# A change to a kernel

A Trainium2 kernel in Tile. Each change is traced through the code before it is run; then its result is given, and at the end why.

## The inputs

From the reference program:

~~~python
D_MODEL = 2048
BATCH = 1
SEQ = 256
DEPTH = 1
CHUNK = 64
GLA_HEADS = 4
GLA_DK = D_MODEL // 2 // GLA_HEADS
GLA_DV = D_MODEL // GLA_HEADS
GLA_RANK = 16
GLA_TAU = 16.0
GMLP_BLOCK = 128
GMLP_GROUPS = 4
GMLP_DG = D_MODEL // GMLP_GROUPS
D_FF = ((8 * D_MODEL + 3 * 256 - 1) // (3 * 256)) * 256
PLE_DIM = 256
ALPHA = (2 * DEPTH) ** 0.25
BETA = (8 * DEPTH) ** -0.25
LN_EPS = 1e-5
SPLIT_SIZES = (
    GLA_HEADS * GLA_DK,
    GLA_HEADS * GLA_DK,
    GLA_HEADS * GLA_DV,
    GLA_HEADS * GLA_DV,
    GLA_HEADS * GLA_RANK,
    D_MODEL,
    D_MODEL,
    D_MODEL,
    D_MODEL,
)
D_IN = sum(SPLIT_SIZES)
kernel_name = "hybrid_gla_gmlp_deepnorm_block"
_first_inputs = setup_inputs
_narrow_inputs = setup_inputs
~~~

The reference program's inputs, by name, type and shape:

~~~text
x: float32 [1, 256, 2048]
p: float32 [1, 1, 256, 256]
ln0_g: float32 [2048]
ln0_b: float32 [2048]
w_in: float32 [1, 2048, 14400]
b_in: float32 [1, 14400]
w_f2: float32 [1, 4, 16, 256]
b_f2: float32 [1, 4, 256]
gla_norm_g: float32 [1, 4, 512]
gmlp_ln_g: float32 [1, 4, 512]
gmlp_ln_b: float32 [1, 4, 512]
w_s: float32 [1, 4, 128, 128]
b_s: float32 [1, 4, 128]
w_o: float32 [1, 2048, 2048]
ln1_g: float32 [1, 2048]
ln1_b: float32 [1, 2048]
w_gu: float32 [1, 2048, 11264]
w_down: float32 [1, 5632, 2048]
w_pg: float32 [1, 2048, 2048]
b_pg: float32 [1, 2048]
w_pu: float32 [1, 256, 2048]
ln2_g: float32 [1, 2048]
ln2_b: float32 [1, 2048]
~~~

## The kernel

This version passes the check below. Parts that the changes do not touch are left out, as marked.

~~~python
from collections import deque
from contextlib import ExitStack
import concourse.bass as bass
import concourse.tile as tile
from concourse import mybir
from concourse.masks import make_identity
from concourse._compat import with_exitstack
F32 = mybir.dt.float32
F32R = mybir.dt.float32r
AF = mybir.ActivationFunctionType
ALU = mybir.AluOpType
P = 128
D = 2048
S = 256
NT = S // P
KT = D // P
CH = 64
NCH = S // CH
H = 4
DK = 256
DV = 512
R = 16
DFF = 5632
CB = 512
XC = 1024
KC = 2
S_V, S_IN, S_U0, S_GA, S_WO, S_PG, S_FF, S_DN = 2, 2, 0, 2, 2, 0, 3, 1
SOON = 150
NSLOT = 22
NT2 = 7
ET = mybir.EngineType
ALPHA = 2.0 ** 0.25
EPS = 1e-5
TAU = 16.0
C_Q, C_K, C_V, C_OG, C_FG, C_U, C_Z, C_GA, C_GB = (
    0, 1024, 2048, 4096, 6144, 6208, 8256, 10304, 12352)
@with_exitstack
def block_kernel(ctx: ExitStack, tc: tile.TileContext, x, p, ln0_g, ln0_b, w_in, b_in, w_f2, b_f2,
                 gla_norm_g, gmlp_ln_g, gmlp_ln_b, w_s, b_s, w_o, ln1_g, ln1_b, w_gu, w_down,
                 w_pg, b_pg, w_pu, ln2_g, ln2_b, out):
    nc = tc.nc
    ctx.enter_context(tc.manual_schedule(engines={ET.SP, ET.Pool}))
    x, out = x[0], out[0]
    p, w_in, b_in, w_f2, b_f2 = p[0, 0], w_in[0], b_in[0], w_f2[0], b_f2[0]
    gla_g = gla_norm_g[0].rearrange("h v -> (h v)")
    gm_g = gmlp_ln_g[0].rearrange("h v -> (h v)")
# ... lines 47 to 50 left out
    const = ctx.enter_context(tc.tile_pool(name="const", bufs=1))
    big = ctx.enter_context(tc.tile_pool(name="big", bufs=NSLOT))
    tmp = ctx.enter_context(tc.tile_pool(name="tmp", bufs=4))
    sm = ctx.enter_context(tc.tile_pool(name="sm", bufs=4))
    pacc = ctx.enter_context(tc.tile_pool(name="pacc", bufs=5, space=bass.MemoryType.PSUM))
    paux = ctx.enter_context(tc.tile_pool(name="paux", bufs=3, space=bass.MemoryType.PSUM))
    def slot(name, dt=F32):
        return big.tile([P, 2048], dt, tag="big", name=name)
    def t2(name):
        return tmp.tile([P, CB], F32, tag="t2", name=name, bufs=NT2)
    def tr(name):
        return tmp.tile([P, CB], F32R, tag="t2", name=name, bufs=NT2)
    def aux(name):
        return paux.tile([P, 512], F32, tag="aux", name=name)
    def acc(name):
        return pacc.tile([P, CB], F32, tag="acc", name=name)
    class Feat:
        def __init__(self, name, per=8, lo_apart=True):
            self.name, self.per, self.tiles = name, per, {}
        def _tile(self, i):
            if i not in self.tiles:
                if self.per == 8:
                    self.tiles[i] = (slot(f"{self.name}h{i}", F32R), slot(f"{self.name}l{i}", F32R))
                else:
                    b = slot(f"{self.name}{i}", F32R)
                    self.tiles[i] = (b[:, :1024], b[:, 1024:])
            return self.tiles[i]
        def at(self, k, a=0, b=S, n=1):
            o = (k % self.per) * S
            return tuple(x[:, o + a:o + b] for x in self._tile(k // self.per))
        def group(self, k, n):
            o = (k % self.per) * S
            return tuple(x[:, o:o + n * S].rearrange("p (k s) -> p k s", s=S)
                         for x in self._tile(k // self.per))
    rows_t = {}
    def rowvec(key, src, c0, b):
        k = key, b // 2
        if k not in rows_t:
            rows_t[k] = tmp.tile([P, 2 * CB], F32, tag="bc", name=f"{key}{b // 2}", bufs=2)
            o = c0 + b // 2 * 2 * CB
            nc.sync.dma_start(rows_t[k], src[o:o + 2 * CB].partition_broadcast(P))
        return rows_t[k][:, b % 2 * CB:(b % 2 + 1) * CB]
    def row2(name, srcs, i, b):
        k = name, b // 2
        if k not in rows_t:
            rows_t[k] = slot(f"{name}r{b // 2}")
            for j, src in enumerate(srcs):
                o = b // 2 * 1024
                nc.sync.dma_start(rows_t[k][:, j * 1024:(j + 1) * 1024],
                                  src[o:o + 1024].partition_broadcast(P))
        return rows_t[k][:, i * 1024 + b % 2 * CB:i * 1024 + (b % 2 + 1) * CB]
# ... lines 102 to 106 left out
    ident = const.tile([P, P], F32, name="ident")
    make_identity(nc, ident)
    mhalf = const.tile([P, 4], F32, name="mhalf")
    nc.vector.memset(mhalf, -0.5)
    warm = const.tile([P, 4], F32, name="warm")
    nc.scalar.activation(warm, mhalf, AF.Copy)
    ROW = {}
    cols = {}
    def load_rows(name, parts):
        rows = const.tile([P, P], F32, name=f"{name}_rows")
        nc.gpsimd.memset(rows, 0.0)
        cols[name] = const.tile([P, P], F32, name=f"{name}_cols")
        r0 = 0
        for key, src in parts:
            n = src.shape[0] // P
            eng = nc.scalar if name == "rows1" else nc.sync
            eng.dma_start(rows[r0:r0 + n, :], src.rearrange("(t q) -> t q", q=P))
            ROW[key] = (name, r0)
            r0 += n
        return rows
    ROWS1 = [("ln0g", ln0_g), ("ln0b", ln0_b)]
    ROWS2 = [("bqk", b_in[0:2048]), ("bf2", b_f2.rearrange("h d -> (h d)")), ("ln1g", ln1_g),
             ("ln1b", ln1_b), ("bs", b_s.rearrange("g i -> (g i)")), ("bfg", b_in[C_FG:C_FG + P])]
    rows1 = load_rows("rows1", ROWS1)
    def col(key, i, n=P):
        name, r0 = ROW[key]
        return cols[name][:n, r0 + i:r0 + i + 1]
    steps = []
    halves = []
    G = {}
    jobs = deque()
    state = {"load": 0, "split": 0, "use": 0, "raw": 0, "hl": 0}
    limit = {"raw": 3, "hl": 4}
    pair_open = {}
    pending = []
    def flush():
        while pending:
            pending.pop()()
    def run_jobs(n):
        with tc.high_priority(offset=SOON):
            while n > 0 and jobs:
                jobs.popleft()()
                n -= 1
    class Raw:
        def __init__(self):
            self.tile, self.left, self.name = None, 0, f"raw{len(halves)}"
    def add_half(raw, q, src, nk, ncol):
        halves.append((raw, q, src, nk, ncol))
        return len(halves)
    def add_step(split, use, need, free_raw=(), free_hl=None, hl=1):
        steps.append({"split": split, "use": use, "need": need, "free_raw": free_raw, "hl": hl,
                      "free_hl": 0, "out": None})
        i = len(steps) - 1
        if hl and free_hl is None:
            steps[i]["free_hl"] += 1
        return i
    def add_chunk(src, nk, ncol, consume, free_hl=None):
        if pair_open:
            raw, q = pair_open.pop("x"), 1
        else:
            raw, q = Raw(), 0
            pair_open["x"] = raw
        need = add_half(raw, q, src, nk, ncol)
        n = nk * ncol
        def split():
            return cut(raw.tile[:, q * 1024:q * 1024 + n], f"w{need}", n)
        return add_step(split, lambda w: consume(w[:, :n], w[:, 1024:1024 + n]), need,
                        (raw,) if q else (), free_hl)
    def cut(src, name, n=1024):
        w = slot(f"{name}_s", F32R)
        hi, lo = w[:, :n], w[:, 1024:1024 + n]
        if len(src.shape) == 3:
            hi, lo = (x.rearrange("p (a c) -> p a c", a=src.shape[1]) for x in (hi, lo))
        nc.scalar.activation(hi, src, AF.Copy)
        nc.vector.tensor_tensor(out=lo, in0=src, in1=hi.bitcast(F32), op=ALU.subtract)
        return w
    def load_one():
        raw, q, src, nk, ncol = halves[state["load"]]
        if raw.tile is None:
            raw.tile = slot(raw.name)
            state["raw"] += 1
        nc.sync.dma_start(raw.tile[:, q * 1024:q * 1024 + nk * ncol].rearrange(
            "p (k c) -> p k c", k=nk), src)
        state["load"] += 1
    def load_ready():
        return state["load"] < len(halves) and (
            halves[state["load"]][0].tile is not None or state["raw"] < limit["raw"])
    def split_one():
        st = steps[state["split"]]
        while state["load"] < st["need"]:
            load_one()
        st["out"] = st["split"]()
        state["hl"] += st["hl"]
        state["raw"] -= len(st["free_raw"])
        state["split"] += 1
    def split_ready():
        return state["split"] < len(steps) and (
            state["hl"] + steps[state["split"]]["hl"] <= limit["hl"])
    def ahead(nload, nsplit):
        while state["load"] < min(nload, len(halves)):
            load_one()
        while state["split"] < min(nsplit, len(steps)):
            split_one()
    pre = {}
    def before(c, fn):
        pre.setdefault(c, []).append(fn)
    def later(n, fn):
        before(state["use"] + n, fn)
    def consume(c):
        assert c == state["use"] and c < state["split"], (c, state)
        st = steps[c]
        st["use"](st["out"])
        state["hl"] -= st["free_hl"]
        state["use"] = c + 1
    def pump(upto=None):
        end = len(steps) if upto is None else upto
        while state["use"] < end:
# ... lines 224 to 237 left out
            run_jobs(2 if len(jobs) > 2 else 1)
    def wcols(w, c0, n=CB):
        return w[:, c0:c0 + n].rearrange("(kt p) c -> p kt c", p=P)
    def mm3(ps, xh, xl, wh, wl, start, stop, **kw):
        nc.tensor.matmul(ps, lhsT=xh, rhs=wh, start=start, stop=False, **kw)
        nc.tensor.matmul(ps, lhsT=xl, rhs=wh, start=False, stop=False, **kw)
        nc.tensor.matmul(ps, lhsT=xh, rhs=wl, start=False, stop=stop, **kw)
    def token_block(src, nk, xT, evac, name, held=None, halves=False):
        flush()
        st = {"w": {}}
        nchunk = (nk + KC - 1) // KC
        h0_, h1_ = held or (0, 0)
        def one(i, n, t, c0=0, c1=CB, ps=None):
            hi, lo = st["w"][i]
            ps = st["ps"][t] if ps is None else ps
            x = xT() if callable(xT) else xT
            for k in range(n):
                kk = i * KC + k
                xh, xl = x.at(kk, t * P, (t + 1) * P)
                mm3(ps[:, c0:c1], xh, xl, hi[:, k * CB + c0:k * CB + c1],
                    lo[:, k * CB + c0:k * CB + c1], kk == 0, kk == nk - 1)
        def size(i):
            return min(KC, nk - i * KC)
        def mk(i):
            def consume(hi, lo):
                if i == 0:
                    st["ps"] = [acc(f"{name}_{t}") for t in range(NT)]
                st["w"][i] = (hi, lo)
                keep = h0_ <= i < h1_
                final = i == nchunk - 1
                one(i, size(i), 0)
                if final:
                    if keep:
                        evac(0, st["ps"][0])
                    else:
                        jobs.append(lambda: evac(0, st["ps"][0]))
                if not keep:
                    one(i, size(i), 1)
                elif i == h1_ - 1 and halves:
                    for j in range(2):
                        ps = st["ps"][1] if j == 0 else acc(f"{name}_1b")
                        for ii in range(h0_, h1_):
                            one(ii, size(ii), 1, j * 256, (j + 1) * 256, ps)
                        evac(1, ps, half=j)
                elif i == h1_ - 1:
                    for ii in range(h0_, h1_):
                        one(ii, size(ii), 1)
                if final and not halves:
                    jobs.append(lambda: evac(1, st["ps"][1]))
            return consume
        for i in range(nchunk):
            keep = h0_ <= i < h1_
            n = add_chunk(src[:, i * KC:i * KC + size(i), :], size(i), CB, mk(i),
                          keep if keep else None)
            if keep and i == h1_ - 1:
                steps[n]["free_hl"] += h1_ - h0_
    def sums(xT, s, name):
        full = slot(f"{name}_full")
        per = xT.per
        for k in range(0, 2 * s, per):
            n = min(per, 2 * s - k)
            h, l = xT.group(k, n)
            nc.vector.tensor_tensor(out=full[:, k * S:(k + n) * S].rearrange("p (k s) -> p k s", s=S),
                                    in0=h.bitcast(F32), in1=l.bitcast(F32), op=ALU.add)
        v = full[:, :2 * s * S].rearrange("p (k o t m) -> p k o t m", o=2, t=2, m=P)
        a11, a12, a21, a22 = v[:, :, 0, 0], v[:, :, 1, 0], v[:, :, 0, 1], v[:, :, 1, 1]
        n = 4 * s * P
        f = slot(f"{name}_f")
        q = f[:, :n].rearrange("p (i k m) -> p i k m", i=4, m=P)
        nc.vector.scalar_tensor_tensor(out=q[:, 0], in0=a21, scalar=-1.0, in1=a22, op0=ALU.mult,
                                       op1=ALU.subtract)
        nc.vector.scalar_tensor_tensor(out=q[:, 1], in0=q[:, 0], scalar=-1.0, in1=a11, op0=ALU.mult,
                                       op1=ALU.subtract)
        nc.vector.tensor_tensor(out=q[:, 2], in0=a11, in1=a21, op=ALU.subtract)
        nc.vector.tensor_tensor(out=q[:, 3], in0=a12, in1=q[:, 1], op=ALU.subtract)
        if 2 * n <= 2048:
            w = slot(f"{name}_s", F32R)
            hi, lo = w[:, :n], w[:, 1024:1024 + n]
        else:
            hi, lo = slot(f"{name}_sh", F32R)[:, :n], slot(f"{name}_sl", F32R)[:, :n]
        nc.scalar.activation(hi, f[:, :n], AF.Copy)
        nc.vector.tensor_tensor(out=lo, in0=f[:, :n], in1=hi.bitcast(F32), op=ALU.subtract)
        return tuple(x.rearrange("p (i k m) -> p i k m", i=4, m=P) for x in (hi, lo))
    def pair_block(srcs, nk, xT, evacs, name, s, sT):
        npair = nk // 2
        st, B, wb = {}, {}, {}
        left = {"C11": npair, "C21": npair, "C12": npair, "C22": npair - s}
        raws = [Raw() for i in range(s)]
        need_of = {}
        def x_of():
            return xT() if callable(xT) else xT
        def mul(key, x, w):
            first = key not in B
            if first:
                B[key] = acc(f"{name}_{key}")
            ps = B[key]
            for j, ((xh, xl), (wh, wl)) in enumerate(zip(x, w)):
                for n, (a, b) in enumerate(((xh, wh), (xl, wh), (xh, wl))):
                    nc.tensor.matmul(ps, lhsT=a, rhs=b, start=first and j == 0 and n == 0,
                                     stop=n == 2, skip_group_check=True)
        def seed(key):
            B[key] = acc(f"{name}_{key}")
            with tc.high_priority(offset=SOON):
                nc.scalar.activation(B[key], B["C12"], AF.Copy)
        def keep(key, nm):
            st[nm] = t2(f"{name}_{nm}")
            with tc.high_priority(offset=SOON):
                nc.scalar.activation(st[nm], B[key], AF.Copy)
        def X(i, o, t):
            return x_of().at(2 * i + o, t * P, (t + 1) * P)
        def SX(q, i):
            h, l = sT()
            return h[:, q, i, :], l[:, q, i, :]
        def W(w, q=0):
            return w[:, q * CB:(q + 1) * CB], w[:, 1024 + q * CB:1024 + (q + 1) * CB]
        def done(key):
            left[key] -= 1
            if left[key] == 0:
                t, c = int(key[1]) - 1, int(key[2]) - 1
                jobs.append(lambda: evacs[c](t, B[key], st.get({"C21": "v", "C22": "p7"}.get(key))))
        def q(i, j, n=1):
            return raws[i].tile[:, j * CB:(j + n) * CB]
# ... lines 360 to 362 left out
            def split():
                w = cut(q(i, 0), f"{name}_a{i}", CB)
                r = raws[i].tile.rearrange("p (q c) -> p q c", c=CB)
                nc.vector.tensor_tensor(out=r[:, 0:4:2, :], in0=r[:, 0:4:3, :],
                                        in1=r[:, 2, :].unsqueeze(1).broadcast_to([P, 2, CB]),
                                        op=ALU.subtract)
                return w
            def use(w):
                mul("C12", [X(i, 0, 0)], [W(w)])
                if i == s - 1:
                    seed("C11")
            add_step(split, use, need_of[i])
        def sb(i):
            def p2(j):
                mul("C11", [X(j, 1, 0)], [W(wb[j], 0)])
                done("C11")
            def use(w):
                wb[i] = w
                mul("C21", [SX(2, i)], [W(w, 1)])
                if i:
                    p2(i - 1)
                if i == s - 1:
                    keep("C21", "p7")
                    p2(i)
            n = add_step(lambda: cut(q(i, 1, 2), f"{name}_b{i}"), use, need_of[i], (),
                         None if i == s - 1 else True)
            if i:
                steps[n]["free_hl"] += 1
        def sc(i):
            def split():
                nc.vector.tensor_tensor(out=q(i, 2), in0=q(i, 0), in1=q(i, 3), op=ALU.add)
                w = cut(q(i, 2), f"{name}_c{i}", CB)
                nc.vector.tensor_tensor(out=q(i, 1), in0=q(i, 1), in1=q(i, 2), op=ALU.subtract)
                return w
            def use(w):
                mul("C12", [SX(1, i)], [W(w)])
                if i == s - 1:
                    keep("C12", "v")
            add_step(split, use, need_of[i])
        def sd(i):
            def use(w):
                mul("C12", [SX(0, i)], [W(w, 0)])
                if i == s - 1:
                    seed("C22")
                mul("C21", [X(i, 1, 1)], [W(w, 1)])
                done("C21")
            add_step(lambda: cut(q(i, 0, 2), f"{name}_d{i}"), use, need_of[i])
        def se(i):
            def use(w):
                mul("C12", [SX(3, i)], [W(w)])
                done("C12")
            add_step(lambda: cut(q(i, 3), f"{name}_e{i}", CB), use, need_of[i], (raws[i],))
        def std(i, c):
            def consume(hi, lo):
                w = [(hi[:, o * CB:(o + 1) * CB], lo[:, o * CB:(o + 1) * CB]) for o in range(2)]
                for t in range(NT):
                    mul(f"C{t + 1}{c + 1}", [X(i, 0, t), X(i, 1, t)], w)
                    done(f"C{t + 1}{c + 1}")
            add_chunk(srcs[c][:, 2 * i:2 * i + 2, :], 2, CB, consume)
        c0 = [(lambda i=i: std(i, 0)) for i in range(s, npair)]
        c1 = [(lambda i=i: std(i, 1)) for i in range(s, npair)]
        if s:
            todo = [lambda i=i: sa(i) for i in range(s)] + [flush]
            todo += [lambda i=i: sb(i) for i in range(s)]
            todo.append(c0.pop(0))
            todo += [lambda i=i: sc(i) for i in range(s)]
            todo.append(c0.pop(0))
            todo += [lambda i=i: sd(i) for i in range(s)]
            for i in range(s):
                if c0:
                    todo.append(c0.pop(0))
                todo.append(lambda i=i: se(i))
                if len(c1) > 2 or not c0:
                    todo.append(c1.pop(0))
            todo += c0 + c1
        else:
            todo = [flush] + [f for x in zip(c0, c1) for f in x]
        for f in todo[:-1]:
            f()
        pending.append(todo[-1])
    def soon(n, fn):
        before(len(steps) + n, fn)
    def pairs(w, c0, xT, evac, name, s, sT, bs=(0, 2), vecs=()):
        for b in bs:
            for key, src, o in vecs:
                soon(8, lambda key=key, src=src, o=o, b=b: rowvec(key, src, o, b))
            pair_block((wcols(w, c0 + b * CB), wcols(w, c0 + (b + 1) * CB)), KT, xT,
                       (evac(b), evac(b + 1)), f"{name}{b}", s, sT)
    def rstd_of(var, n, name, eps_scale=None):
        v = sm.tile([P, 4], F32, tag="rs", name=f"{name}_v", bufs=6)
        if eps_scale is None:
            nc.vector.tensor_scalar(out=v[:, :n], in0=var, scalar1=EPS, scalar2=None, op0=ALU.add)
        else:
            nc.vector.tensor_scalar(out=v[:, :n], in0=var, scalar1=eps_scale, scalar2=EPS,
                                    op0=ALU.mult, op1=ALU.add)
        r = sm.tile([P, 4], F32, tag="rs", name=f"{name}_r", bufs=6)
        nc.gpsimd.tensor_tensor(out=r[:, :n], in0=v[:, :n], in1=mhalf[:, :n], op=ALU.pow)
        return r
    def ln_stats_part(stats, j, src):
        nc.vector.bn_stats(out=stats[:, j, :], in_=src)
    def ln_finish(stats, n, name):
        mv = sm.tile([P, 2], F32, tag="mv", name=f"{name}_mv", bufs=6)
        nc.vector.bn_aggr(out=mv, in_=stats[:, :n, :])
        return mv, rstd_of(mv[:, 1:2], 1, name)
    def stats_tile(name):
        return sm.tile([P, 4, 6], F32, tag="st", name=name, bufs=6)
    def transpose4(src, name):
        ps = aux(name)
        for i in range(4):
            nc.tensor.transpose(ps[:, i * P:(i + 1) * P], src[:, i * P:(i + 1) * P], ident)
        return ps
    def split_to(src, xT, k0, t, eng=nc.vector):
        oh, ol = (x[:, :, t * P:(t + 1) * P] for x in xT.group(k0, 4))
        pv = src.rearrange("p (k s) -> p k s", s=P)
        nc.scalar.activation(oh, pv, AF.Copy)
        eng.tensor_tensor(out=ol, in0=pv, in1=oh.bitcast(F32), op=ALU.subtract)
    def affine(eng, out, in_, key, k):
        if eng is nc.scalar:
            nc.scalar.activation(out, in_, AF.Identity, bias=col(key + "b", k), scale=col(key + "g", k))
        else:
            eng.tensor_scalar(out=out, in0=in_, scalar1=col(key + "g", k),
                              scalar2=col(key + "b", k), op0=ALU.mult, op1=ALU.add)
    def turn_gain(ps, key, c, name, eng):
        a = t2(name)
        for i in range(4):
            sl = slice(i * P, (i + 1) * P)
            affine(eng, a[:, sl], ps[:, sl], key, c * 4 + i)
        return a
    def ln_turn(src, xT, t, c, key, name):
        ps = transpose4(src[t][:, c * CB:(c + 1) * CB], f"{name}_ps{t}_{c}")
        a = turn_gain(ps, key, c, f"{name}_{t}_{c}", nc.scalar if c == 3 else nc.vector)
        split_to(a, xT, c * 4, t)
    def pair_ps(src, k0, name):
        ps = aux(f"{name}_ps{k0}")
        for i in range(2):
            for t in range(NT):
                nc.tensor.transpose(ps[:, i * S + t * P:i * S + (t + 1) * P],
                                    src[t][:, (k0 + i) * P:(k0 + i + 1) * P], ident)
        return ps
    def pair_gain(ps, k0, key, name, eng):
        a = t2(f"{name}_{k0}")
        for i in range(2):
            sl = slice(i * S, (i + 1) * S)
            affine(eng, a[:, sl], ps[:, sl], key, k0 + i)
        return a
    def pair_split(a, xT, k0):
        xh, xl = xT.at(k0, 0, 2 * S)
        nc.scalar.activation(xh, a, AF.Copy)
        nc.vector.tensor_tensor(out=xl, in0=a, in1=xh.bitcast(F32), op=ALU.subtract)
    def ln_norm(src, dst, st, name):
        mv, r = ln_finish(st, 4, name)
        nc.vector.tensor_scalar(out=dst, in0=src, scalar1=mv[:, 0:1], scalar2=r[:, 0:1],
                                op0=ALU.subtract, op1=ALU.mult)
    def residual(g, b, c, name):
        gt, bt = (row2(name, (g, b), i, c) for i in range(2))
        for t in range(NT):
            y = h0[t][:, c * CB:(c + 1) * CB]
            nc.gpsimd.tensor_tensor(out=y, in0=y, in1=gt, op=ALU.mult)
            nc.gpsimd.tensor_tensor(out=y, in0=y, in1=bt, op=ALU.add)
    h0 = xs
    h0T = Feat("h0T")
    st0 = [stats_tile(f"st0_{t}") for t in range(NT)]
    def turn_rows(name, rows):
        ps = aux(f"{name}_ps")
        nc.tensor.transpose(ps[:, :P], rows, ident)
        nc.scalar.activation(cols[name], ps[:, :P], AF.Copy)
    def keep_busy(n, name):
        ps = aux(name)
        for i in range(n):
            nc.tensor.transpose(ps[:, :P], ident, ident)
    wsT = tuple(const.tile([P, 512], F32R, name=f"wsT{i}") for i in range(2))
    def wf_job():
        wf = G["wf"] = slot("wf")[:64, :H * DK]
        nc.gpsimd.memset(wf, 0.0)
        for h in range(H):
            nc.sync.dma_start(wf[h * R:(h + 1) * R, h * DK:(h + 1) * DK], w_f2[h])
    def ws_job():
        ws = t2("ws")
        nc.sync.dma_start(ws.rearrange("p (g j) -> p g j", g=4), w_s.rearrange("g i j -> i g j"))
        ps = aux("wsT_ps")
        for g in range(4):
            nc.tensor.transpose(ps[:, g * P:(g + 1) * P], ws[:, g * P:(g + 1) * P], ident)
        wt = t2("wsT")
        nc.scalar.activation(wt, ps, AF.Copy)
        nc.vector.memset(wt.rearrange("p (g i) -> p g i", g=4)[CH:P, :, 0:CH], 0.0)
        nc.scalar.activation(wsT[0], wt, AF.Copy)
        nc.vector.tensor_tensor(out=wsT[1], in0=wt, in1=wsT[0].bitcast(F32), op=ALU.subtract)
    def s0():
        return G["s0"]
    def v_evac(b):
        def evac(t, ps, add=None):
            if "v" not in G:
                G["v"] = [[slot(f"v{i}_{tt}", F32R) for tt in range(NT)] for i in range(2)]
            a = t2(f"av{b}_{t}")
            if add is not None:
                nc.vector.tensor_tensor(out=a, in0=ps, in1=add, op=ALU.add)
                ps = a
            nc.vector.tensor_tensor(out=a, in0=ps, in1=rowvec("bv", b_in, C_V, b), op=ALU.add)
            vh, vl = (x[t][:, b * CB:(b + 1) * CB] for x in G["v"])
            nc.scalar.activation(vh, a, AF.Copy)
            nc.vector.tensor_tensor(out=vl, in0=a, in1=vh.bitcast(F32), op=ALU.subtract)
        return evac
    for b in range(2):
        token_block(wcols(w_in, C_V + b * CB), KT, h0T, v_evac(b), f"v{b}", held=(0, 2) if b == 0 else None)
    if S_V:
        before(len(steps) - 4, lambda: G.update(s0=sums(h0T, S_V, "sv")))
        before(len(steps), lambda: limit.update(raw=4, hl=5))
        pairs(w_in, C_V, h0T, v_evac, "v", S_V, s0, (2,), [("bv", b_in, C_V)])
        flush()
        before(len(steps), lambda: limit.update(raw=3, hl=4))
    else:
        for b in range(2, 4):
            token_block(wcols(w_in, C_V + b * CB), KT, h0T, v_evac(b), f"v{b}")
    for c in range(4):
        before(30 + 5 * c, lambda c=c: residual(ln0_g, ln0_b, c, "ln0"))
    before(10, lambda: G.update(rows2=load_rows("rows2", ROWS2)))
    before(14, lambda: turn_rows("rows2", G["rows2"]))
    before(14, wf_job)
    before(26, ws_job)
    def start():
        mv, r, nb = [None] * NT, [None] * NT, [None] * NT
        def stats(t, c0, c1):
            for c in range(c0, c1):
                ln_stats_part(st0[t], c, xs[t][:, c * CB:(c + 1) * CB])
        def norm_dve(t):
            nb[t] = sm.tile([P, 1], F32, tag="nb", name=f"ln0_nb{t}")
            nc.vector.scalar_tensor_tensor(out=nb[t], in0=mv[t][:, 0:1], scalar=-1.0,
                                           in1=r[t][:, 0:1], op0=ALU.mult, op1=ALU.mult)
            nc.vector.tensor_scalar(out=h0[t][:, :1024], in0=h0[t][:, :1024], scalar1=mv[t][:, 0:1],
                                    scalar2=r[t][:, 0:1], op0=ALU.subtract, op1=ALU.mult)
        def norm_act(t):
            for c in (2, 3):
                sl = slice(c * CB, (c + 1) * CB)
                nc.scalar.activation(h0[t][:, sl], h0[t][:, sl], AF.Identity, bias=nb[t],
                                     scale=r[t][:, 0:1])
        def quad(t, c=0):
            return transpose4(h0[t][:, c * CB:(c + 1) * CB], f"h0t_ps{t}_{c}")
# ... lines 600 to 615 left out
        mv[1], r[1] = ln_finish(st0[1], 4, "ln0_1")
        a0 = turn_gain(q0, "ln0", 0, "h0t_0", nc.vector)
        norm_dve(1)
        ahead(4, 1)
        split_to(a0, h0T, 0, 0, nc.gpsimd)
        q1 = quad(1)
        ps = pair_ps(h0, 4, "h0t")
        a1 = turn_gain(q1, "ln0", 0, "h0t_1", nc.vector)
        ahead(4, 2)
        a = pair_gain(ps, 4, "ln0", "h0t", nc.scalar)
        split_to(a1, h0T, 0, 1, nc.gpsimd)
        pair_split(a, h0T, 4)
        consume(0)
        for c in range(1, 8):
# ... lines 630 to 635 left out
            if k0 < KT:
                a = pair_gain(ps, k0, "ln0", "h0t", nc.vector if c % 2 else nc.scalar)
                ahead(c + 4, c + 2)
                pair_split(a, h0T, k0)
            else:
                ahead(c + 4, c + 3)
    with tc.manual_schedule():
        start()
    fgT = const.tile([64, S], F32, name="fgT")
    def fg_consume(i):
        def consume(hi, lo):
            if i == 0:
                G["fg_ps"] = aux("fg_ps")
            ps = G["fg_ps"][:, :S]
            for k in range(8):
                kk = i * 8 + k
                mm3(ps, hi[:, k * P:(k + 1) * P], lo[:, k * P:(k + 1) * P],
                    *h0T.at(kk), kk == 0, kk == KT - 1)
            if i == 1:
                nc.scalar.activation(fgT, ps[:64], AF.Identity, bias=col("bfg", 0, 64))
                decay_steps()
        return consume
    for i in range(2):
        add_chunk(wcols(w_in, C_FG, P)[:, i * 8:(i + 1) * 8, :], 8, P, fg_consume(i))
    def decay_logits():
        G["qk"] = [slot("qT"), slot("kT")]
# ... lines 662 to 677 left out
    def decay_log(i):
        lg = G["dec"][1]
        sl = slice((i % 2) * 1024, (i % 2 + 1) * 1024)
        if i < 2:
            nc.scalar.activation(lg[:, sl], lg[:, sl], AF.Exp, scale=-1.0)
        else:
            nc.scalar.activation(lg[:, sl], lg[:, sl], AF.Ln, bias=1.0)
    def decay_scan(tl):
        mn, lg = G["dec"]
        for n in range(NCH):
            a = slice(tl * S + n * CH, tl * S + (n + 1) * CH)
            nc.vector.tensor_tensor_scan(out=mn[:, a], data0=mn[:, a], data1=lg[:, a],
                                         initial=0.0, op0=ALU.add, op1=ALU.subtract)
    def decay_ends():
        cum = G["dec"][0].rearrange("p (t n c) -> p t n c", n=NCH, c=CH)
        be = const.tile([P, 8, NCH], F32, name="be")
        nc.vector.tensor_copy(be, cum[:, :, :, CH - 1])
        es = const.tile([P, 8, NCH, NCH], F32, name="es")
# ... lines 696 to 703 left out
    def decay_exp(i):
        (mn, lg), be = G["dec"], G["be"]
        n = 4 * NCH
        sl = slice(i * 1024, (i + 1) * 1024)
        bev = be.rearrange("p t n -> p (t n)")[:, i * n:(i + 1) * n].unsqueeze(2).broadcast_to([P, n, CH])
        m = mn[:, sl].rearrange("p (g c) -> p g c", c=CH)
        nc.vector.tensor_tensor(out=m, in0=bev, in1=m, op=ALU.subtract)
        later(3, lambda: nc.scalar.activation(lg[:, sl], mn[:, sl], AF.Exp, scale=1.0 / TAU))
    def decay_steps():
        later(2, decay_logits)
        for i, n in enumerate((4, 5, 7, 8)):
            later(n, lambda i=i: decay_log(i))
        for i in range(8):
            later(9 + i, lambda i=i: decay_scan(i))
        later(17, decay_ends)
        for i in range(2):
            later(18 + 2 * i, lambda i=i: decay_exp(i))
    def feat_block(c0, evac, name):
        st = {}
        src = wcols(w_in, c0)
        def mk(i):
            def consume(hi, lo):
                if i == 0:
                    st["ps"] = [pacc.tile([P, CB], F32, tag="acc", name=f"{name}_{t}")
                                for t in range(2)]
                for k in range(KC):
                    kk = i * KC + k
                    for f in range(4):
                        o = k * CB + f * P
                        ps = st["ps"][f // 2][:, (f % 2) * S:(f % 2 + 1) * S]
                        mm3(ps, hi[:, o:o + P], lo[:, o:o + P], *h0T.at(kk),
                            kk == 0 and f % 2 == 0, kk == KT - 1, skip_group_check=True)
                if i == KT // KC - 1:
# ... lines 737 to 741 left out
    def q_evac(b):
        def evac(f, ps):
            for j in range(2):
                tl = b * 4 + f * 2 + j
                nc.scalar.activation(G["qk"][0][:, tl * S:(tl + 1) * S], ps[:, j * S:(j + 1) * S],
                                     AF.Identity, bias=col("bqk", tl))
        return evac
    def k_evac(b):
        def evac(f, ps):
            for j in range(2):
                tl = b * 4 + f * 2 + j
                nc.vector.scalar_tensor_tensor(
                    out=G["qk"][1][:, tl * S:(tl + 1) * S], in0=ps[:, j * S:(j + 1) * S],
                    scalar=col("bqk", 8 + tl),
                    in1=G["dec"][1][:, tl * S:(tl + 1) * S], op0=ALU.add, op1=ALU.mult)
            if b == 1 and f == 1:
                for h in range(H):
                    jobs.append(lambda h=h: gla_query(h))
                    jobs.append(lambda h=h: gla_scores(h))
                    jobs.append(lambda h=h: gla_out(h))
# ... lines 762 to 794 left out
        def q(tl, n):
            return G["qk"][0][:, (2 * h + tl) * S + n * CH:(2 * h + tl) * S + (n + 1) * CH]
        def k(tl, m):
            return G["qk"][1][:, (2 * h + tl) * S + m * CH:(2 * h + tl) * S + (m + 1) * CH]
# ... lines 799 to 812 left out
    def gla_out(h):
# ... lines 814 to 818 left out
        ss = sm.tile([P, 4], F32, tag="ss", name=f"ss{h}")
# ... lines 820 to 829 left out
        for t in range(NT):
            nc.vector.scalar_tensor_tensor(out=ya[t][:, hs], in0=pso[t], scalar=r[:, t:t + 1],
                                           in1=gbc, op0=ALU.mult, op1=ALU.mult)
    def biased(t, ps, key, src, c0, b, add=None):
        a = t2(f"a_{key}{b}_{t}")
        if add is not None:
            nc.vector.tensor_tensor(out=a, in0=ps, in1=add, op=ALU.add)
            ps = a
        nc.vector.tensor_tensor(out=a, in0=ps, in1=rowvec(f"b_{key}", src, c0, b), op=ALU.add)
        return a
    def og_evac(b):
        def evac(t, ps, add=None):
            a = biased(t, ps, "og", b_in, C_OG, b, add)
            nc.scalar.activation(a, a, AF.Silu)
            y = G["ya"][t][:, b * CB:(b + 1) * CB]
            nc.vector.tensor_tensor(out=y, in0=y, in1=a, op=ALU.mult)
        return evac
    soon(4, lambda: rowvec("b_og", b_in, C_OG, 0))
    for b in range(2):
        token_block(wcols(w_in, C_OG + b * CB), KT, h0T, og_evac(b), f"og{b}")
    n_act = len(steps) - 2
    before(len(steps) - 3, lambda: G.update(s0=sums(h0T, S_IN, "s0")))
    before(len(steps), lambda: limit.update(raw=4, hl=5))
    pairs(w_in, C_OG, h0T, og_evac, "og", S_IN, s0, (2,), [("b_og", b_in, C_OG)])
    def gm_row(i, b):
        return row2("gm", (gm_g, gm_b), i, b)
    def z_evac(b):
        def evac(t, ps, add=None):
            if b == 0 and t == 0:
                G["yb"] = [slot(f"yb{t}") for t in range(NT)]
            a = biased(t, ps, "z", b_in, C_Z, b, add)
            nc.scalar.activation(a, a, AF.Gelu)
            st = stats_tile(f"zst{b}_{t}")
            nc.vector.bn_stats(out=st[:, 0, :], in_=a)
            mv, r = ln_finish(st, 1, f"zln{b}_{t}")
            nc.vector.scalar_tensor_tensor(out=a, in0=a, scalar=mv[:, 0:1],
                                           in1=gm_row(0, b), op0=ALU.subtract,
                                           op1=ALU.mult)
            nc.vector.scalar_tensor_tensor(out=a, in0=a, scalar=r[:, 0:1],
                                           in1=gm_row(1, b), op0=ALU.mult, op1=ALU.add)
            w = []
            def parts():
                ah, al = tr(f"zh{b}_{t}"), tr(f"zl{b}_{t}")
                nc.scalar.activation(ah, a, AF.Copy)
                nc.vector.tensor_tensor(out=al, in0=a, in1=ah.bitcast(F32), op=ALU.subtract)
                w.extend((ah, al))
            def mix():
                ah, al = w
                po = aux(f"sg{b}_{t}")
                gs = slice(b * P, (b + 1) * P)
                mm3(po, wsT[0][:, gs], wsT[1][:, gs], ah, al, True, True)
                nc.scalar.activation(G["yb"][t][:, b * CB:(b + 1) * CB], po, AF.Identity,
                                     bias=col("bs", b))
            later(7, parts)
            later(11, mix)
        return evac
    soon(8, lambda: gm_row(0, 0))
    pairs(w_in, C_Z, h0T, z_evac, "z", 0, s0, (0,), [("b_z", b_in, C_Z)])
    soon(8, lambda: gm_row(0, 2))
    pairs(w_in, C_Z, h0T, z_evac, "z", 0, s0, (2,), [("b_z", b_in, C_Z)])
    def yb_evac(key, c0, b, fn):
        def evac(t, ps, add=None):
            a = biased(t, ps, key, b_in, c0, b, add)
            nc.scalar.activation(a, a, fn)
            y = G["yb"][t][:, b * CB:(b + 1) * CB]
            nc.vector.tensor_tensor(out=y, in0=y, in1=a, op=ALU.mult)
        return evac
    pairs(w_in, C_U, h0T, lambda b: yb_evac("u", C_U, b, AF.Gelu), "u", S_U0, s0, (0,), [("b_u", b_in, C_U)])
    pairs(w_in, C_U, h0T, lambda b: yb_evac("u", C_U, b, AF.Gelu), "u", S_IN, s0, (2,),
          [("b_u", b_in, C_U)])
    pairs(w_in, C_GB, h0T, lambda b: yb_evac("gb", C_GB, b, AF.Sigmoid), "gb", S_IN, s0, (0, 2), [("b_gb", b_in, C_GB)])
    def ga_evac(b):
        def evac(t, ps, add=None):
            if "mT" not in G:
                G["mT"] = Feat("mT")
            a = biased(t, ps, "ga", b_in, C_GA, b, add)
            nc.scalar.activation(a, a, AF.Sigmoid)
            cs = slice(b * CB, (b + 1) * CB)
            nc.vector.tensor_tensor(out=a, in0=a, in1=G["ya"][t][:, cs], op=ALU.mult)
            nc.vector.tensor_tensor(out=a, in0=a, in1=G["yb"][t][:, cs], op=ALU.add)
            def tr():
                split_to(transpose4(a, f"mtp{b}_{t}"), G["mT"], b * 4, t)
            jobs.append(tr)
        return evac
    before(len(steps), lambda: limit.update(raw=3, hl=4))
    pairs(w_in, C_GA, h0T, ga_evac, "ga", S_GA, s0, (0,), [("b_ga", b_in, C_GA)])
    soon(2, lambda: rowvec("b_ga", b_in, C_GA, 2))
    for b in range(2, 4):
        token_block(wcols(w_in, C_GA + b * CB), KT, h0T, ga_evac(b), f"ga{b}")
    st1 = [stats_tile(f"st1_{t}") for t in range(NT)]
    def wo_evac(b):
        def evac(t, ps, add=None):
            r = h0[t][:, b * CB:(b + 1) * CB]
            nc.vector.scalar_tensor_tensor(out=r, in0=r, scalar=ALPHA, in1=ps, op0=ALU.mult, op1=ALU.add)
            if add is not None:
                nc.vector.tensor_tensor(out=r, in0=r, in1=add, op=ALU.add)
            ln_stats_part(st1[t], b, r)
            if b == 3:
                ln_norm(h0[t], h0[t], st1[t], f"ln1_{t}")
        return evac
    before(len(steps) - 5, lambda: G.update(sm=sums(G["mT"], S_WO, "sm")))
    before(len(steps), lambda: limit.update(raw=4, hl=5))
    pairs(w_o, 0, lambda: G["mT"], wo_evac, "wo", S_WO, lambda: G["sm"], (0,))
    flush()
    before(len(steps), lambda: limit.update(raw=3, hl=4))
    for b in range(2, 4):
        token_block(wcols(w_o, b * CB), KT, lambda: G["mT"], wo_evac(b), f"wo{b}",
                    held=(4, 8) if b == 3 else None)
    class PT:
        def __init__(self, x):
            self.x = x
        def at(self, k, a=0, b=S):
            return tuple(x[:, k * S + a:k * S + b] for x in self.x)
    def p_job():
        pT = tr("pT0"), tr("pT1")
        G["pT"] = PT(pT)
        pin = t2("pin").rearrange("p (t c) -> p t c", t=NT)
        nc.sync.dma_start(pin, p.rearrange("(t q) c -> q t c", q=P))
        ps = aux("pT_ps")
        for k in range(2):
            for t in range(NT):
                nc.tensor.transpose(ps[:, k * S + t * P:k * S + (t + 1) * P],
                                    pin[:, t, k * P:(k + 1) * P], ident)
        nc.scalar.activation(pT[0], ps, AF.Copy)
        nc.vector.tensor_tensor(out=pT[1], in0=ps, in1=pT[0].bitcast(F32), op=ALU.subtract)
    before(len(steps) - 16, p_job)
    def pu_evac(b):
        def evac(t, ps):
            if "pu" not in G:
                G["pu"] = [slot(f"pu{t}") for t in range(NT)]
            nc.scalar.activation(G["pu"][t][:, b * CB:(b + 1) * CB], ps, AF.Copy)
        return evac
# ... lines 962 to 965 left out
    def h1T_get():
        return h1T["x"]
    def turn1(t, c):
        if "x" not in h1T:
            h1T["x"] = Feat("h1T")
        ln_turn(h0, h1T["x"], t, c, "ln1", "h1t")
    for c in range(4):
        before(n_pu - 2 + c // 2, lambda c=c: turn1(0, c))
        before(n_pu + 1 + min(c, 2), lambda c=c: turn1(1, c))
    r1 = h0
    def s1():
        return G["s1"]
    def pg_evac(b):
        def evac(t, ps, add=None):
            cs = slice(b * CB, (b + 1) * CB)
            a = biased(t, ps, "pg", b_pg, 0, b, add)
            nc.scalar.activation(a, a, AF.Sigmoid)
            nc.vector.tensor_tensor(out=a, in0=a, in1=G["pu"][t][:, cs], op=ALU.mult)
            nc.vector.scalar_tensor_tensor(out=r1[t][:, cs], in0=r1[t][:, cs], scalar=ALPHA, in1=a,
                                           op0=ALU.mult, op1=ALU.add)
        return evac
    silu_t = {}
    def gate_evac(j):
        def evac(t, ps, add=None):
            a = t2(f"gt{j}_{t}")
            if add is not None:
                nc.vector.tensor_tensor(out=a, in0=ps, in1=add, op=ALU.add)
                ps = a
            nc.scalar.activation(a, ps, AF.Silu)
            silu_t[(j, t)] = a
        return evac
    def up_evac(j, part, k0):
        def evac(t, ps, add=None):
            if ("act", part) not in G:
                G["act", part] = Feat(f"act{part}_", 4)
            act = G["act", part]
            a = silu_t.pop((j, t))
            if add is not None:
                u = t2(f"up{j}_{t}")
                nc.vector.tensor_tensor(out=u, in0=ps, in1=add, op=ALU.add)
                ps = u
            nc.vector.tensor_tensor(out=a, in0=a, in1=ps, op=ALU.mult)
            def tr():
                split_to(transpose4(a, f"atp{j}_{t}"), act, k0, t)
            jobs.append(tr)
        return evac
    st2 = [sm.tile([P, 8, 6], F32, tag="st8", name=f"st2_{t}", bufs=2) for t in range(NT)]
    def load_gb2():
        G["gb2"] = [slot(f"gb2_{i}") for i in range(2)]
        nc.sync.dma_start(G["gb2"][0], ln2_g.partition_broadcast(P))
        nc.sync.dma_start(G["gb2"][1], ln2_b.partition_broadcast(P))
    def ln2_out(t):
# ... lines 1018 to 1020 left out
        nb = sm.tile([P, 1], F32, tag="nb", name=f"ln2_nb{t}")
        nc.vector.scalar_tensor_tensor(out=nb, in0=mv[:, 0:1], scalar=-1.0, in1=r[:, 0:1],
                                       op0=ALU.mult, op1=ALU.mult)
        for c in (3, 0, 1, 2):
            sl = slice(c * CB, (c + 1) * CB)
            if c == 3:
                nc.scalar.activation(y[:, sl], y[:, sl], AF.Identity, bias=nb, scale=r[:, 0:1])
                nc.gpsimd.tensor_tensor(out=y[:, sl], in0=y[:, sl], in1=g[:, sl], op=ALU.mult)
                nc.gpsimd.tensor_tensor(out=y[:, sl], in0=y[:, sl], in1=b[:, sl], op=ALU.add)
            else:
                nc.vector.scalar_tensor_tensor(out=y[:, sl], in0=y[:, sl], scalar=mv[:, 0:1],
                                               in1=g[:, sl], op0=ALU.subtract, op1=ALU.mult)
# ... lines 1033 to 1037 left out
    def down_evac(b, last):
        def evac(t, ps, add=None, half=None):
            c0, c1 = (0, CB) if half is None else (half * 256, (half + 1) * 256)
            r = r1[t][:, b * CB:(b + 1) * CB]
            nc.vector.tensor_tensor(out=r[:, c0:c1], in0=r[:, c0:c1], in1=ps[:, c0:c1], op=ALU.add)
            if add is not None:
                nc.vector.tensor_tensor(out=r, in0=r, in1=add, op=ALU.add)
            if last:
                for c in range(c0, c1, 256):
                    nc.vector.bn_stats(out=st2[t][:, (b * CB + c) // 256, :], in_=r[:, c:c + 256])
                if b == 3 and c1 == CB:
                    ln2_out(t)
        return evac
    for c in range(4):
        soon(5 + 3 * c, lambda c=c: residual(ln1_g, ln1_b, c, "ln1"))
    soon(3, lambda: rowvec("b_pg", b_pg, 0, 0))
    for b in range(4):
        if b == 2:
            soon(3, lambda: rowvec("b_pg", b_pg, 0, 2))
        token_block(wcols(w_pg, b * CB), KT, h1T_get, pg_evac(b), f"pg{b}",
                    held=(0, 4) if b == 0 else None)
    before(len(steps) - 8, lambda: G.update(s1=sums(h1T["x"], S_FF, "s1")))
    j = 0
    for part, npair in enumerate((3, 3, 3, 2)):
        k_first = j * 4
        before(len(steps), lambda: limit.update(raw=S_FF + 2, hl=5))
        for i in range(npair):
            pair_block((wcols(w_gu, j * CB), wcols(w_gu, DFF + j * CB)), KT, h1T_get,
                       (gate_evac(j), up_evac(j, part, i * 4)), f"gu{j}", S_FF, s1)
            j += 1
        before(len(steps) + (npair - 1) * 2, lambda: run_jobs(100))
        src = [w_down[k_first * P:(k_first + npair * 4) * P, b * CB:(b + 1) * CB].rearrange(
            "(kt p) c -> p kt c", p=P) for b in range(4)]
        act = lambda part=part: G["act", part]
        if S_DN:
            before(len(steps) - 6, lambda part=part: G.update(sd=sums(G["act", part], S_DN, f"sd{part}")))
            before(len(steps), lambda: limit.update(raw=4, hl=5))
        for b in (0, 2):
            if S_DN and (part < 3 or b == 0):
                pair_block(src[b:b + 2], npair * 4, act,
                           (down_evac(b, part == 3), down_evac(b + 1, part == 3)),
                           f"dn{part}_{b}", S_DN, lambda: G["sd"])
        if part < 3 and S_DN:
            continue
        for b in range(2 if S_DN else 0, 4):
            last = part == 3 and b == 3
            if last:
                before(len(steps) - 6, load_gb2)
            token_block(src[b], npair * 4, act, down_evac(b, part == 3),
                        f"dn{part}_{b}", held=(0, 4) if last else None, halves=last)
    pump(8)
    with tc.manual_schedule(engines={ET.Activation}):
        pump(n_act)
    pump()
    run_jobs(100)
_INS = ["x", "p", "ln0_g", "ln0_b", "w_in", "b_in", "w_f2", "b_f2", "gla_norm_g", "gmlp_ln_g",
        "gmlp_ln_b", "w_s", "b_s", "w_o", "ln1_g", "ln1_b", "w_gu", "w_down", "w_pg", "b_pg",
        "w_pu", "ln2_g", "ln2_b"]
_OUTS = [((1, 256, 2048), "float32")]
def kernel(**inputs):
# ... lines 1098 to 1104 left out
    for name in _INS:
        a = _np.ascontiguousarray(inputs[name])
        arrays[f"in_{name}_dram"] = a
        args.append(nc.dram_tensor(f"in_{name}_dram", a.shape, _mybir.dt.from_np(a.dtype),
                                   kind="ExternalInput").ap())
    for i, (shape, dtype) in enumerate(_OUTS):
        dt = _mybir.dt.from_np(_np.dtype(dtype))
        args.append(nc.dram_tensor(f"out_{i}_dram", shape, dt, kind="ExternalOutput").ap())
# ... lines 1113 to 1118 left out
~~~

## The check

Each version is built for the chip and then run in the instruction-level simulator with its race detector on. The run must end, and the outputs must be finite and agree with the reference within bounds. A version can fail by a data race, a semaphore race, a deadlock, NaN or inf, wrong values, a read of memory that it has not written, or a refusal by the build. The simulator fills memory that was never written with NaN and refuses most reads of bytes that still belong to an earlier tile. Tile gives a tile its slot at its first write; tiles of one tag take their slots in the order in which the code first writes them, while other ready work may be reordered; a deadlock over slots is found when the kernel is built.

## Change 1, to the kernel above

~~~diff
--- before.py
+++ after.py
@@ -24,7 +24,7 @@
 CB = 512
 XC = 1024
 KC = 2
-S_V, S_IN, S_U0, S_GA, S_WO, S_PG, S_FF, S_DN = 2, 2, 0, 2, 2, 0, 3, 1
+S_V, S_OG, S_Z, S_U, S_GB, S_GA, S_WO, S_FF, S_DN = 2, 3, 2, 3, 3, 2, 2, 3, 2
 SOON = 150
 NSLOT = 22
 NT2 = 7
@@ -442,8 +442,9 @@
         pending.append(todo[-1])
     def soon(n, fn):
         before(len(steps) + n, fn)
-    def pairs(w, c0, xT, evac, name, s, sT, bs=(0, 2), vecs=()):
+    def pairs(w, c0, xT, evac, name, s, sT, bs=(0, 2), vecs=(), raw=None, hl=5):
         for b in bs:
+            before(len(steps), lambda: limit.update(raw=raw or max(s + 2, 3), hl=hl))
             for key, src, o in vecs:
                 soon(8, lambda key=key, src=src, o=o, b=b: rowvec(key, src, o, b))
             pair_block((wcols(w, c0 + b * CB), wcols(w, c0 + (b + 1) * CB)), KT, xT,
@@ -565,8 +566,8 @@
     for b in range(2):
         token_block(wcols(w_in, C_V + b * CB), KT, h0T, v_evac(b), f"v{b}", held=(0, 2) if b == 0 else None)
     if S_V:
-        before(len(steps) - 4, lambda: G.update(s0=sums(h0T, S_V, "sv")))
-        before(len(steps), lambda: limit.update(raw=4, hl=5))
+        before(len(steps) - 8, lambda: limit.update(raw=4))
+        before(len(steps) - 5, lambda: G.update(s0=sums(h0T, S_V, "sv")))
         pairs(w_in, C_V, h0T, v_evac, "v", S_V, s0, (2,), [("bv", b_in, C_V)])
         flush()
         before(len(steps), lambda: limit.update(raw=3, hl=4))
@@ -574,7 +575,7 @@
         for b in range(2, 4):
             token_block(wcols(w_in, C_V + b * CB), KT, h0T, v_evac(b), f"v{b}")
     for c in range(4):
-        before(30 + 5 * c, lambda c=c: residual(ln0_g, ln0_b, c, "ln0"))
+        before(62 + 5 * c, lambda c=c: residual(ln0_g, ln0_b, c, "ln0"))
     before(10, lambda: G.update(rows2=load_rows("rows2", ROWS2)))
     before(14, lambda: turn_rows("rows2", G["rows2"]))
     before(14, wf_job)
@@ -848,9 +849,8 @@
     for b in range(2):
         token_block(wcols(w_in, C_OG + b * CB), KT, h0T, og_evac(b), f"og{b}")
     n_act = len(steps) - 2
-    before(len(steps) - 3, lambda: G.update(s0=sums(h0T, S_IN, "s0")))
-    before(len(steps), lambda: limit.update(raw=4, hl=5))
-    pairs(w_in, C_OG, h0T, og_evac, "og", S_IN, s0, (2,), [("b_og", b_in, C_OG)])
+    before(len(steps) - 3, lambda: G.update(s0=sums(h0T, max(S_OG, S_U, S_GB), "s0")))
+    pairs(w_in, C_OG, h0T, og_evac, "og", S_OG, s0, (2,), [("b_og", b_in, C_OG)])
     def gm_row(i, b):
         return row2("gm", (gm_g, gm_b), i, b)
     def z_evac(b):
@@ -884,7 +884,7 @@
             later(11, mix)
         return evac
     soon(8, lambda: gm_row(0, 0))
-    pairs(w_in, C_Z, h0T, z_evac, "z", 0, s0, (0,), [("b_z", b_in, C_Z)])
+    pairs(w_in, C_Z, h0T, z_evac, "z", S_Z, s0, (0,), [("b_z", b_in, C_Z)])
     soon(8, lambda: gm_row(0, 2))
     pairs(w_in, C_Z, h0T, z_evac, "z", 0, s0, (2,), [("b_z", b_in, C_Z)])
     def yb_evac(key, c0, b, fn):
@@ -894,10 +894,10 @@
             y = G["yb"][t][:, b * CB:(b + 1) * CB]
             nc.vector.tensor_tensor(out=y, in0=y, in1=a, op=ALU.mult)
         return evac
-    pairs(w_in, C_U, h0T, lambda b: yb_evac("u", C_U, b, AF.Gelu), "u", S_U0, s0, (0,), [("b_u", b_in, C_U)])
-    pairs(w_in, C_U, h0T, lambda b: yb_evac("u", C_U, b, AF.Gelu), "u", S_IN, s0, (2,),
+    pairs(w_in, C_U, h0T, lambda b: yb_evac("u", C_U, b, AF.Gelu), "u", 0, s0, (0,), [("b_u", b_in, C_U)])
+    pairs(w_in, C_U, h0T, lambda b: yb_evac("u", C_U, b, AF.Gelu), "u", S_U, s0, (2,),
           [("b_u", b_in, C_U)])
-    pairs(w_in, C_GB, h0T, lambda b: yb_evac("gb", C_GB, b, AF.Sigmoid), "gb", S_IN, s0, (0, 2), [("b_gb", b_in, C_GB)])
+    pairs(w_in, C_GB, h0T, lambda b: yb_evac("gb", C_GB, b, AF.Sigmoid), "gb", S_GB, s0, (0, 2), [("b_gb", b_in, C_GB)])
     def ga_evac(b):
         def evac(t, ps, add=None):
             if "mT" not in G:
@@ -911,8 +911,7 @@
                 split_to(transpose4(a, f"mtp{b}_{t}"), G["mT"], b * 4, t)
             jobs.append(tr)
         return evac
-    before(len(steps), lambda: limit.update(raw=3, hl=4))
-    pairs(w_in, C_GA, h0T, ga_evac, "ga", S_GA, s0, (0,), [("b_ga", b_in, C_GA)])
+    pairs(w_in, C_GA, h0T, ga_evac, "ga", S_GA, s0, (0,), [("b_ga", b_in, C_GA)], 3, 4)
     soon(2, lambda: rowvec("b_ga", b_in, C_GA, 2))
     for b in range(2, 4):
         token_block(wcols(w_in, C_GA + b * CB), KT, h0T, ga_evac(b), f"ga{b}")
@@ -928,7 +927,6 @@
                 ln_norm(h0[t], h0[t], st1[t], f"ln1_{t}")
         return evac
     before(len(steps) - 5, lambda: G.update(sm=sums(G["mT"], S_WO, "sm")))
-    before(len(steps), lambda: limit.update(raw=4, hl=5))
     pairs(w_o, 0, lambda: G["mT"], wo_evac, "wo", S_WO, lambda: G["sm"], (0,))
     flush()
     before(len(steps), lambda: limit.update(raw=3, hl=4))
~~~

### Trace

1. Hunks in order.
 - Constants: `S_OG, S_U, S_GB` become 3, `S_Z` 2, `S_DN` goes 1→2; `S_FF` stays 3.
 - `pairs` sets `limit` itself (`raw = max(s+2, 3)`, `hl=5`).
 - v phase: `raw=4` at `len(steps)-8`, and `sums` one step earlier.
 - ln0 `residual` hooks move from 30+5c to 62+5c (tag `big`, rows `ln0r0/1`; h0).
 - og: `s0` is built with s=3. z, u and gb get new s. ga passes 3, 4. wo takes its limit from `pairs`.
 - The down loop's text is unchanged, but `S_DN=2` alters its steps, its `sums` and its hooks.

2. Names. `S_IN`, `S_U0` and `S_PG` vanish. Every printed use of `S_IN` and `S_U0` is replaced, and `S_PG` has no printed use. `s0` is a function defined before the pairs. This closes.

3. `sums(h0T, 3)`. `per=8`, so one trip with k=0, n=6. `full[:, :1536]` is written, and v views exactly 2·3·256=1536. n=4·3·128=1536 and 2n=3072>2048, so hi and lo take two slots. Users with s=2 (z, ga) read `SX(q,i)` for i=0,1 as `h[:, q, i, :]` of a view with k=3. Quarter q is still indexed properly, and each i is independent of s. This closes by the rearrange.

4. Can a shared s0 be stale? G["s0"] goes from sv (s=2) to s0 (s=3) at `len(steps)-3` of og. The v pair block has been flushed and consumed long before. This closes.

5. `sums(act, 2)`. `per=4`, 2s=4, so one trip `group(0,4)`. n=1024 and 2n=2048, so one slot holds hi 0:1024 and lo 1024:2048. It reads k 0..3, all written by the part's first gate/up block (`i*4 = 0`). These are the same writers as for s=1, which read k 0,1. Legal.

6. `pair_block` counts with s=2. Parts 0-2: nk=12, npair=6, c0 and c1 have 4 each. Part 3: nk=8, npair=4, c0 and c1 have 2 each. Two `c0.pop(0)` empty c0; the loop then emits se(0), c1, se(1), c1. C11 gets 2+2 dones, C21 2+2, C12 2+2, and C22 2=npair−s. The counts agree. C22 is seeded in sd(1), before c1.

7. Slots of `big` (22). In z s=2: h0 2, h0T 4, ya 2, s0 2, yb 2, gm row 1, raw 4, hl 5 = 22. In u and gb s=3: 2+4+2+2+2+5+5=22. In ga: 2+4+2+2+2+mT 2+3+4=21, and later mT 4 without s0. These fit. The moved ln0 rows live at 72 to 77, beside v 4, qk 2, decay tiles, raw 3, hl 4 and possibly ya 2. `gla_query`, part of `gla_out` and `decay_logits` are left out, so whether that sum passes 22 stays open.

8. Residual at 62..77: h0 is not read again before wo, and the normalisation is in `start`, so a later multiply by gain changes nothing. It is still before `wo_evac`.

9. Down phase order, the place where unchanged text meets a new s. Let L = len(steps) when the loop reaches `before(len(steps) + (npair - 1) * 2, lambda: run_jobs(100))`. The last std of the last gate/up block is still in `pending` (`pending.append(todo[-1])`). The down block begins `todo = [sa(i) for i in range(s)] + [flush]`.
 - s=1: L sa0, L+1 last gate/up std, L+2 sb0.
 - s=2: L sa0, L+1 sa1, L+2 last gate/up std, L+3 sb0, L+4 sb1, L+5 std(2,0), L+6 sc0.

10. Does the job drain still come after that std? Outer npair=3 (parts 0-2): the hook is at L+4, after L+2, so the evacuations and their transposes are all issued. Outer npair=2 (part 3): the hook is at L+2. `before` runs it ahead of consuming L+2. With s=1 the std was at L+1 and the drain covered it; with s=2 the drain empties a queue that does not yet hold the last two evacuations.

11. Follow part 3 by hand. Consuming L+2 is std(7,1) of gu10: it makes both C12 and C22 reach 0, so jobs=[up t0, up t1]. Each step ends with `run_jobs(2 if len(jobs) > 2 else 1)`.
 - After L+2: length 2, one job runs: up t0, which appends tr0. Queue [up t1, tr0].
 - After L+3 (sb0, no evacuation added): one job: up t1. Queue [tr0, tr1].
 - sb1 at L+4 brings C11 from 4 to 2, with no evacuation. After it, one job: tr0. Queue [tr1].
 - L+5, std(2,0): `mul(f"C{t + 1}{c + 1}", [X(i, 0, t), X(i, 1, t)], w)` for t=0 and t=1. i=2 reads act k=4 and 5, tile index 1 of the Feat with per=4.

12. Who writes those bytes? Only gu10's tr0 and tr1, through `split_to(transpose4(a, ...), act, k0, t)` with k0=4. tr0 wrote columns t=0 of k 4..7. tr1, which writes columns 128:256 of each k, is still in the queue. So the matmul for C21 reads `x.at(4, 128, 256)` and `x.at(5, 128, 256)` of hi and lo before any write to them in the code. Tile tracks dependencies in code order, so tr1 becomes a write after this read and nothing makes the read wait.

13. Could something close it? Part of `pump` is left out, but the printed tail runs one or two jobs a step, and the hook's name and its use through `later` put it before the step. The earlier `act` parts have other Feat tiles (`act3_`), so no old valid data of this tile is there. The slot is a recycled `big` slot whose bytes belong to an earlier tile.

14. Weighing. The part-3 read in steps 11 and 12 follows from the printed step order on any schedule. The slot count near step 74 (step 7) is only possible, and would show at the build as a deadlock. The arithmetic, the shapes and the new s0 hold. The forecast is a refused read of act bytes not yet written by this tile.

Verdict before the run: it reads memory that it has not written, or goes out of bounds (chance of passing: 14 in 100).

### Result

The version read memory that it had not written, or went out of bounds.

~~~text
RuntimeError: Attempt to read data for sbuf tensor act3_1_11987 (id: 1387) accessed memory that's potentially conflicting with
  - w540_s_11841 (line 58, id: 1371)
~~~

## Trying a fix

Steps 10 to 12 found it: `act3_1_11987` (id: 1387) is part 3's tile index 1, read before gu10's queued tr1. `w540_s_11841` (line 58, id: 1371) is the slot's earlier tile. The drain must follow step L+S_DN; `S_DN` 2 exposed its dependence on `npair` alone.

~~~diff
--- before.py
+++ after.py
@@ -1064,5 +1064,5 @@
                        (gate_evac(j), up_evac(j, part, i * 4)), f"gu{j}", S_FF, s1)
             j += 1
-        before(len(steps) + (npair - 1) * 2, lambda: run_jobs(100))
+        before(len(steps) + max((npair - 1) * 2, S_DN + 1), lambda: run_jobs(100))
         src = [w_down[k_first * P:(k_first + npair * 4) * P, b * CB:(b + 1) * CB].rearrange(
             "(kt p) c -> p kt c", p=P) for b in range(4)]
~~~

In part 3 the hook moves from L+2 to L+3, after the flushed gu10 step has queued both evacuations and before std(2,0) at L+5. `run_jobs(100)` also takes the transposes they append. Parts 0 to 2 keep L+4. No tile is added, but the drain's place can alter waits for `t2` and `acc` slots, and the unrun tail, with its held chunks and `load_gb2`, may hide another fault. Passing is likely. Chance of passing: 85 in 100.

The patched version passed the check.

The passing run confirms that issuing part 3's drain one step later closes the refused read; the patched version was not run on a chip. The patch cures the fault, keeps the whole change and leaves parts 0 to 2 at L+4. It fits `S_DN` up to 2: at 3, `c0` in part 3's `pair_block` holds one entry, so the second `c0.pop(0)` fails while the kernel is traced; and `sa(2)`, at L+2, would come before the pending std at L+3 and read k=4 ahead of any drain that waits for that std.

## Why change 1 failed

The rule comes from the code and the message: the transposing job must be issued before the first matmul on its columns. With `S_DN = 1` the last std sat at L+1, ahead of the drain at L+2, and that protected the read. A chip would be harmed: the matmul would sum leftover weight data, since no write precedes the read.

The trace in hindsight. The forecast was right, and by the real cause. Steps 9 to 12 decided it; the counts L+2 and L+5 and the queue left at [tr1] recount correctly, although they rest on the left-out part of `pump` for the number of jobs run and for hooks running before the step.

Step 7 is false where it says "The moved ln0 rows live at 72 to 77". `before(62 + 5 * c, ...)` gives 62, 67, 72 and 77, so `ln0r0` is first used at 62 and only `ln0r1` at 72. Its doubt about more than 22 slots is settled for a build deadlock: the failing version was built and reached the simulator. The patched version keeps those slot demands and passed.

To carry over. When a block's leading step count changes, recompute every hook placed at a fixed offset from `len(steps)` against the pending step of the block before it. Do so for each trip count, here `npair` 3 and 2, and check that the queued jobs that write a tile are run before its first reader.
